# A change to a kernel

A Trainium2 kernel in raw Bass. Each change is traced through the code before it is run; then its result is given, and at the end why.

## The inputs

From the reference program:

~~~python
D_MODEL = 1024
BATCH = 1
SEQ = 512
DEPTH = 1
CHUNK = 64
Q_BLOCK = 128
ROPE_THETA = 10000.0
EPS = 1e-6
GN_EPS = 1e-5
NEG_BIG = -1e30
A_HEADS = 8
A_HEAD_DIM = 64
IDX_HEADS = 8
IDX_DIM = 64
TOPK_MAX = 256
A_WIDTH = A_HEADS * A_HEAD_DIM
R_HEADS = 4
R_QK_DIM = 128
R_V_DIM = 256
R_WIDTH = R_HEADS * R_V_DIM
D_FF = 2816
PLE_DIM = 256
IN_SPLITS = (
    A_HEADS * A_HEAD_DIM,
    A_HEAD_DIM,
    A_HEAD_DIM,
    IDX_HEADS * IDX_DIM,
    IDX_DIM,
    IDX_HEADS,
    R_HEADS * R_QK_DIM,
    R_HEADS * R_QK_DIM,
    R_HEADS * R_V_DIM,
    R_HEADS * R_V_DIM,
    D_MODEL,
    D_MODEL,
)
IN_WIDTH = sum(IN_SPLITS)
N_MIXERS = 4
NORM_EPS = 1e-6
GLA_HEADS = 4
GLA_DK = D_MODEL // 2
GLA_DV = D_MODEL
GLA_RANK = 16
GLA_TAU = 16.0
GLA_CHUNK = 64
GLA_IN = 2 * GLA_DK + 2 * GLA_DV + GLA_RANK
RWKV_HEAD = 64
RWKV_HEADS = D_MODEL // RWKV_HEAD
RWKV_DECAY_RANK = 64
RWKV_A_RANK = 64
RWKV_GATE_RANK = 128
RWKV_GN_EPS = 64e-5
RWKV_SHIFT_MIXES = 6
SB_HEADS = 16
def setup_inputs(seed=0):
    out = dict(first_inputs(seed))
    for name, value in second_inputs(seed + 1).items():
        if name != "x":
            out[name + "_2"] = value
    return out
def setup_inputs(seed=0):
    import zlib
    import numpy as np
    out = dict(_drawn_inputs(seed))
    spreads = {}
    factors = {'ffn1_norm': 3.48,
     'ret_gn': 4.979,
     'ffn2_norm': 3.613,
     'ple_norm': 31.231,
     'l0_gla_out_norm_2': 5.097,
     'l0_norm2_2': 4.155,
     'l0_ffn_conv_b_2': 4.284,
     'final_norm_2': 8.376}
    for name, (base, spread) in spreads.items():
        noise = np.random.default_rng([zlib.crc32(name.encode()), seed]).standard_normal(out[name].shape)
        drawn = base * np.exp(spread * noise) if base else spread * noise
        out[name] = jnp.asarray(drawn.astype(out[name].dtype))
    for name, factor in factors.items():
        out[name] = (out[name] * factor).astype(out[name].dtype)
    return out
~~~

## The kernel

This version passes the check below. Parts that the changes do not touch are left out, as marked.

~~~python
from contextlib import ExitStack
import numpy as np
import concourse.bass as bass
from concourse import mybir
F32 = mybir.dt.float32
F32R = mybir.dt.float32r
I32 = mybir.dt.int32
ALU = mybir.AluOpType
ACT = mybir.ActivationFunctionType
AX_X = mybir.AxisListType.X
P = 128
S = 512
NT = S // P
D = 1024
KD = D // P
FF = 2816
KF = FF // P
CHUNK = 64
TOPK = min(256, S // 4)
TOPK_STEPS = 8
A_HEADS, A_DIM = 8, 64
AVW = A_DIM + A_HEADS
R_HEADS, R_QK, R_V = 4, 128, 256
G_HEADS, G_DK, G_DV, G_RANK, G_TAU = 4, 128, 256, 16, 16.0
# ... lines 25 to 29 left out
RING = 4
BANKS = 4
SLAB = 8 * P
# ... lines 33 to 43 left out
NCOLS = sum(n for _, n in VECTORS)
C_ID, C_MASK, C_INV_A, C_INV_R, C_SGN_A, C_SGN_R, NCONST = 0, P, P + CHUNK, P + CHUNK + 1, P + CHUNK + 2, P + CHUNK + 3, P + CHUNK + 4
# ... lines 46 to 110 left out
        self.first = {}
    def up(self, name):
        self.first[name] = (self.slabs, self.tiles)
# ... lines 114 to 119 left out
        self.first[name] = (self.slabs, self.tiles)
# ... lines 121 to 130 left out
        self.first[name] = (self.slabs, self.tiles)
# ... lines 132 to 139 left out
def layer_program(nc, A, out):
# ... lines 141 to 151 left out
    with ExitStack() as ctx:
        def sb(name, shape, dt=F32, on=ctx):
            return on.enter_context(nc.sbuf_tensor(name, shape, dt))
        def sem(name):
            return ctx.enter_context(nc.semaphore(name))
        w_raw = sb("w_raw", [P, RING, SLAB])
        w_hi = sb("w_hi", [P, RING, SLAB], F32R)
        w_lo = sb("w_lo", [P, RING, SLAB], F32R)
        h = sb("h", [P, KD, S])
        u_hi = sb("u_hi", [P, KD, S], F32R)
        u_lo = sb("u_lo", [P, KD, S], F32R)
        tmp = sb("tmp", [P, 6, S])
        side = sb("side", [P, 2, S])
        ssum = sb("ssum", [P, S])
        rstd = sb("rstd", [P, S])
        ones = sb("ones", [P, P])
        cols = sb("cols", [P, NCOLS])
        consts = sb("consts", [P, NCONST])
# ... lines 170 to 172 left out
        gate_t, up_t, sq = tmp[:, 0:2, :], tmp[:, 2:4, :], tmp[:, 4:6, :]
# ... lines 174 to 211 left out
        with ExitStack() as region:
# ... lines 213 to 215 left out
            with ExitStack() as inner:
                proj = sb("proj", [P, KD, S], F32, inner)
                p_raw = sb("p_raw", [P, 2, S], F32, inner)
                p_hi = sb("p_hi", [P, 2, S], F32R, inner)
                p_lo = sb("p_lo", [P, 2, S], F32R, inner)
# ... lines 221 to 231 left out
        acc = ctx.enter_context(nc.psum_tensor("acc", [P, BANKS, S], F32))
        aux = ctx.enter_context(nc.psum_tensor("aux", [P, 4, S], F32))
        tok_ms, tok_out = aux[:, 0, 16:24], aux[:, 0, 32:40]
        raw_loaded = [sem(f"raw_loaded{i}") for i in range(RING)]
        x_loaded = [sem(f"x_loaded{i}") for i in range(KD)]
        vec_loaded = sem("vec_loaded")
        consts_loaded = sem("consts_loaded")
# ... lines 239 to 243 left out
        hi_ready = sem("hi_ready")
        lo_ready = sem("lo_ready")
        slab_used = sem("slab_used")
        tile_done = sem("tile_done")
        tile_freed = sem("tile_freed")
        u_hi_ready = sem("u_hi_ready")
        u_ready = sem("u_ready")
        sq_ready = sem("sq_ready")
        sq_added = sem("sq_added")
        stat_done = sem("stat_done")
        ms2_ready = sem("ms2_ready")
        diag_ready = sem("diag_ready")
        rstd_spread = sem("rstd_spread")
# ... lines 257 to 259 left out
        dve_step = sem("dve_step")
# ... lines 261 to 263 left out
        hid_ready = sem("hid_ready")
# ... lines 265 to 300 left out
        plain_copied = sem("plain_copied")
# ... lines 302 to 308 left out
        gke_ready = sem("gke_ready")
        gs_done = sem("gs_done")
        gsc_ready = sem("gsc_ready")
        gkv_done = sem("gkv_done")
        gst_ready = sem("gst_ready")
        go_sq = sem("go_sq")
        gon_ready = sem("gon_ready")
# ... lines 316 to 322 stand in the diff
        for s in MIX:
            if s[0] == "rlo":
                split_steps += [(s, 0), (s, 1)]
            elif s[0] in ("attend", "mg"):
                split_steps += [(s, 0)]
        split_steps += [(("gt", c), 0) for c in range(KD)]
        made_steps = [s for s in split_steps if s[0][0] != "attend"]
# ... lines 330 to 334 left out
        for s in attend_steps:
            pt_base[s] = sum(2 * (t[1] + 1) for t in attend_steps[:attend_steps.index(s)])
        FFNS = 3
        def nth(steps, step):
            return steps.index(step)
# ... lines 340 to 358 left out
        def blk(b):
            return slice(b * P, (b + 1) * P)
# ... lines 361 to 364 left out
        def _(sp):
            def load(n, src):
                if n >= RING:
                    sp.wait_ge(lo_ready, n - RING + 1)
                sp.dma_start(w_raw[:, n % RING, 0:plan.width[n]], src).then_inc(raw_loaded[n % RING], 16)
            def load_up(name, w, first=0):
                n0 = plan.first[name][0]
                with sp.Fori(first // RING, 2 * KF // RING) as i:
                    for j in range(RING):
                        sp.wait_ge(lo_ready, i * RING + (n0 + j - RING + 1))
                        sp.dma_start(w_raw[:, (n0 + j) % RING, :], w[i * RING + j]).then_inc(raw_loaded[(n0 + j) % RING], 16)
            def load_down(name, w):
                n0 = plan.first[name][0]
                with sp.Fori(0, 2) as i:
                    for j in range(4 * DOWN_SLABS):
                        width, at = plan.width[n0 + j], (j % DOWN_SLABS) * SLAB
# ... lines 381 to 395 stand in the diff
            mix_end = plan.first["up2"][0]
            loaded = [mix0]
            def load_mix(upto):
                while loaded[0] < min(upto, mix_end):
                    n = loaded[0]
                    load(n, A["w_avw"] if n == avw else A["w_mix"][n - mix0 - (n > avw)])
                    loaded[0] += 1
            load_mix(mix0 + 3)
            sp.wait_ge(tile_done, plan.first["mix"][1])
            sp.dma_start(dec[:, :], A["decay"][0]).then_inc(dec_loaded, 16)
            for step in MIX:
                n, t = plan.first[step]
                load_mix(n + 6)
                if step[0] in ROPE:
                    z = nth(rope_steps, step)
                    half = 64 if step[0] in ("rq", "rk") else 32
                    sp.wait_ge(tile_freed, t + 1)
                    for g in range(P // half):
                        to, of = g * half, (g ^ 1) * half
                        sp.dma_start(up_t[to:to + half, z % 2, :], gate_t[of:of + half, z % 2, :]).then_inc(swapped[z % 2], 16)
                if step == ("rot", "kk"):
                    sp.wait_ge(rope_ready, 1)
                    for rows in (slice(0, 64), slice(64, 128)):
                        sp.dma_start(ikd[rows, :], wts[0:64, 0:S]).then_inc(keys_copied, 16)
                        sp.dma_start(akd[rows, :], wts[64:128, 0:S]).then_inc(keys_copied, 16)
                if step[0] == "ry" and step[1] + 1 < R_HEADS:
                    sp.wait_ge(rw_ready, NT * (step[1] + 1))
                    sp.dma_start(dec[:, :], A["decay"][step[1] + 1]).then_inc(dec_loaded, 16)
            load_up("up2", A["w_up2"])
# ... lines 425 to 428 left out
            sp.wait_ge(tile_done, plan.first["ple"][1])
            sp.dma_start(p_raw[:, :, :], A["pT"]).then_inc(ple_loaded, 16)
# ... lines 431 to 440 left out
            for c in range(KD):
                sp.wait_ge(out_ready, c + 1)
                sp.dma_start(out[c], h[:, c, :]).then_inc(out_stored, 16)
            sp.wait_ge(out_stored, 16 * KD)
        @block.gpsimd
        def _(pool):
# ... lines 447 to 449 left out
            def lo_part(slot, width, count):
                pool.wait_ge(hi_ready, count)
                pool.tensor_tensor(w_lo[:, slot, 0:width], w_raw[:, slot, 0:width], w_hi[:, slot, 0:width].bitcast(F32),
                                   ALU.subtract).then_inc(lo_ready, 1)
            def lo_run(n0, n1):
                rounds = (n1 - n0) // RING
                if rounds:
                    with pool.Fori(0, rounds) as i:
                        for j in range(RING):
                            lo_part((n0 + j) % RING, SLAB, i * RING + (n0 + j + 1))
                for n in range(n0 + rounds * RING, n1):
                    lo_part(n % RING, SLAB, n + 1)
            def lo_down(n0):
                with pool.Fori(0, 2) as i:
                    for j in range(4 * DOWN_SLABS):
                        lo_part((n0 + j) % RING, plan.width[n0 + j], i * (4 * DOWN_SLABS) + (n0 + j + 1))
            def rotate(of):
# ... lines 467 to 473 left out
                    pool.wait_ge(rs_done, NT * of[1])
                if kind == "aq":
                    pool.wait_ge(idx_scored, A_HEADS * len(index_units))
                pool.tensor_tensor(dst, x, cos, ALU.mult)
                pool.wait_ge(swapped[z % 2], 16 * sum(2 if s[0] in ("rq", "rk") else 4 for s in rope_steps[z % 2:z + 1:2]))
                pool.tensor_tensor(y, y, sin, ALU.mult).then_inc(rotated, 1)
                pool.wait_ge(rotated, z + 1)
                pool.tensor_tensor(dst, dst, y, ALU.add).then_inc(rope_ready, 1)
            def at(name):
                return plan.first[name][0]
            lo_run(0, at("down1"))
            lo_down(at("down1"))
            n = at("mix")
            for step in MIX:
                slabs = PROJECTS.get(step[0], (0, 0))[0]
                while n < plan.first[step][0] + slabs + RING and n < at("up2"):
                    lo_part(n % RING, plan.width[n], n + 1)
                    n += 1
                if step[0] == "rv":
                    for i in range(2):
                        pool.wait_ge(mean_ready, 2 * step[1] + i + 1)
                        part, mean = rv[:, step[1] % 2, 2 * i:2 * i + 2, :], v_mean[:, 4 * (step[1] % 2) + 2 * i:4 * (step[1] % 2) + 2 * i + 2]
                        pool.tensor_tensor(part, part, mean.unsqueeze(2).to_broadcast([P, 2, R_V]), ALU.add).then_inc(rv_ready, 1)
                if step[0] == "rlo":
                    for half in range(2):
                        pool.wait_ge(split_hi, nth(split_steps, (step, half)) + 1)
                        c = 2 * step[1] + half
                        pool.tensor_tensor(yr_lo[:, c, :], y_sq[:, half, :], yr_hi[:, c, :].bitcast(F32), ALU.subtract).then_inc(yr_ready, 1)
# ... lines 502 to 510 left out
        def _(act):
            done = [0]
            def hi_part(slot, width, count, used):
# ... lines 514 to 516 left out
                act.activation(w_hi[:, slot, 0:width], w_raw[:, slot, 0:width], ACT.Copy).then_inc(hi_ready, 1)
            def split_slabs(upto):
                while done[0] < min(upto, N):
                    n = done[0]
                    used = None
                    if n >= RING:
                        kind, count = plan.release[n - RING]
                        used = (tile_done if kind == "tile" else slab_used, count)
                    hi_part(n % RING, plan.width[n], load_count(n), used)
                    done[0] += 1
            def norm_chunk(k, c, gain, tile=None):
                if tile is not None:
                    act.wait_ge(tile_freed, tile + 1)
                if gain is not None:
                    act.activation(u_hi[:, c, :], h[:, c, :], ACT.Copy, scale=gain).then_inc(u_hi_ready, 1)
                e = SQ[k] + c
                if e >= 2:
                    act.wait_ge(sq_added, e - 1)
                act.activation(sq[:, e % 2, :], h[:, c, :], ACT.Square).then_inc(sq_ready, 1)
            def root_tok(stat):
                act.wait_ge(stat_done, stat)
                act.activation(tok_root[:, 0:NT], aux[:, 0, 0:NT], ACT.Sqrt, bias=eps[:, 0:1], scale=1.0 / D).then_inc(root_ready, 1)
            def root(k):
                act.wait_ge(stat_done, k + 1)
                act.activation(sq[:, 1, :], aux[:, 0, :], ACT.Sqrt, bias=eps[:, 0:1], scale=1.0 / D).then_inc(root_ready, 1)
            def ffn_up(f, name):
                n0, t0 = plan.first[name]
                def pair(b, i2, i4, split_a, split_b):
# ... lines 545 to 548 left out
                    act.activation(hid_hi[:, i2 + b, :], up_t[:, b, :], ACT.Copy).then_inc(prod_hi, 1)
# ... lines 550 to 561 left out
            def conv_up(f, name):
                n0, t0 = plan.first[name]
                def conv_col(vector, i2, p, part):
                    return cols[:, bass.ds(i2 + (COL[vector] + part * KF + p), 1)]
                def last_tap(part, dst, i2, p):
                    act.wait_ge(tile_freed, i2 * 2 + (t0 + 2 * p + part + 1))
                    act.activation(dst, (z_gate, z_up)[part][:, 2:2 + S], ACT.Identity, scale=conv_col("conv_w2", i2, p, part),
                                   bias=conv_col("conv_b", i2, p, part)).then_inc(conv_tap, 1)
                def hidden_hi(i2, p):
                    act.wait_ge(prod_ready, i2 + (f * KF + p + 1))
                    act.activation(hid_hi[:, i2 + p, :], conv_v, ACT.Copy).then_inc(prod_hi, 1)
# ... lines 573 to 583 left out
                pair(0, 0, lambda: split_slabs(n0 + RING + 1), lambda: split_slabs(n0 + RING + 2), True)
                rounds = KF // 2 - 1
                with act.Fori(0, rounds) as i:
                    for p in (1, 2):
                        def ahead(j):
                            n = n0 + RING + j
                            hi_part(n % RING, SLAB, i * 16 + load_count(n), (tile_done, i * 4 + (t0 + j + 1)))
                        pair(i * 2, p, lambda: ahead(2 * p), lambda: ahead(2 * p + 1))
                done[0] = n0 + RING + 2 * (2 * rounds + 1)
                pair(0, KF - 1, lambda: split_slabs(n0 + RING + 2 * KF - 1), lambda: split_slabs(n0 + RING + 2 * KF))
                hidden_hi(0, KF - 1)
            def ffn_down(name, k, gain):
                n0, t0 = plan.first[name]
                for m in range(KD):
                    if m < KD - 1:
                        split_slabs(n0 + DOWN_SLABS * (m + 1) + RING)
                    norm_chunk(k, m, gain(m), t0 + m)
                    if name == "down2" and m == KD - 1:
                        split_slabs(plan.first["ple"][0] + 2)
# ... lines 603 to 609 stand in the diff
                        table(m - 1)
            def table(i):
                dst, scale = TABLES[i][2:]
                act.wait_ge(angle_ready, i + 1)
                act.activation(dst, gate_t[:, 1, :], ACT.Sin, scale=1.0 if scale is None else consts[:, scale:scale + 1]).then_inc(table_ready, 1)
            def split_to_hi(step, half, dst, src):
                act.wait_ge(split_in, nth(made_steps, (step, half)) + 1)
# ... lines 617 to 634 stand in the diff
            ffn_down("down1", 1, lambda m: col("mix_norm", m))
            root_tok(2)
            for step in MIX:
                kind = step[0]
                n, t = plan.first[step]
                if kind in GATES:
                    split_slabs(n + PROJECTS[kind][0] + RING)
# ... lines 642 to 649 left out
                elif kind == "index":
                    nk = (step[1] + 1) * P
                    for hd in range(2 * step[2], 2 * step[2] + 2):
# ... lines 653 to 656 left out
                        act.activation(sq[:, j % 2, 0:nk], aux[:, 2 + j % 2, 0:nk], ACT.Relu, scale=A_DIM ** -0.5).then_inc(idx_relu, 1)
# ... lines 658 to 675 left out
                elif kind == "attend":
                    b = step[1]
                    for g in range(2 * (b + 1)):
                        gg = pt_base[step] + g
                        act.wait_ge(pt_done, gg + 1)
                        act.activation(pt[:, gg % 2, :], aux[:, gg % 2, :], ACT.Copy).then_inc(pt_ready, 1)
                    act.wait_ge(tile_freed, t + 1)
                    act.activation(ya_hi[:, :, blk(b)], tmp[:, 0, :].rearrange("p (c q) -> p c q", c=4), ACT.Copy).then_inc(split_hi, 1)
# ... lines 684 to 728 left out
            for step in GLA:
# ... lines 730 to 752 left out
                elif kind == "gsc":
# ... lines 754 to 757 left out
                    act.activation(gket[:, :, :], aux[:, 3, :].rearrange("p (a b) -> p a b", a=NT), ACT.Copy).then_inc(gke_ready, 1)
                elif kind == "gout":
                    r = step[1]
                    for tt in range(NT):
# ... lines 762 to 764 left out
                        act.activation(sq[:, tt % 2, 0:G_DV], go[:, r, tt, :], ACT.Square,
# ... lines 766 to 776 left out
                split_slabs(n + PROJECTS.get(kind, (0, 0))[0] + RING)
            root(9)
            conv_up(2, "up3")
            ffn_down("down3", 6, lambda m: None)
            root(10)
        @block.vector
        def _(dve):
            step_no = [0]
            def link(ins):
                step_no[0] += 1
                ins.then_inc(dve_step, 1)
                dve.wait_ge(dve_step, step_no[0])
            def col(name, c):
                return cols[:, COL[name] + c:COL[name] + c + 1]
            def norm_chunk(k, c, gain):
                if gain is not None:
# ... lines 793 to 809 stand in the diff
            def newton(dst, x, root):
                link(dve.reciprocal(root, root))
                link(dve.tensor_tensor(x, x, root, ALU.mult))
                link(dve.tensor_tensor(x, x, root, ALU.mult))
                link(dve.tensor_scalar(x, x, -0.5, 1.5, ALU.mult, ALU.add))
                return dve.tensor_tensor(dst, x, root, ALU.mult)
            def rstd_of_norm(roots, count):
                dve.wait_ge(root_ready, roots)
                inverse_root(rstd[:, :], aux[:, 0, :], 1.0 / D, NORM_EPS, sq[:, 0, :], sq[:, 1, :]).then_inc(rstd_ready, 1)
                dve.wait_ge(rstd_ready, count)
            def spread_diag(i, tok):
                return dve.tensor_tensor(sq[:, i, :].rearrange("p (a b) -> p a b", a=NT), ident.unsqueeze(1).to_broadcast([P, NT, P]),
                                         tok.unsqueeze(2).to_broadcast([P, NT, P]), ALU.mult)
            def rstd_by_token(roots, count, k):
                dve.wait_ge(root_ready, roots)
                link(inverse_root(tok_out[:, 0:NT], aux[:, 0, 0:NT], 1.0 / D, NORM_EPS, tok_ms[:, 0:NT], tok_root[:, 0:NT]))
                spread_diag(0, tok_out[:, 0:NT]).then_inc(diag_ready, 1)
                dve.tensor_copy(rstd_tok[:, :], tok_out[:, 0:NT])
                dve.wait_ge(rstd_spread, SPREAD.index(k) + 1)
                dve.tensor_copy(rstd[:, :], aux[:, 1, :]).then_inc(rstd_ready, 1)
                dve.wait_ge(rstd_ready, count)
            def ffn_up(f, name):
                t0 = plan.first[name][1]
                with dve.Fori(0, KF // 2) as i:
                    for b in range(2):
                        dve.wait_ge(tile_done, i * 4 + (t0 + 2 * b + 1))
                        dve.tensor_tensor(gate_t[:, b, :], acc[:, (t0 + 2 * b) % BANKS, :], rstd[:, :], ALU.mult).then_inc(tile_freed, 1)
                        dve.wait_ge(tile_done, i * 4 + (t0 + 2 * b + 2))
                        dve.tensor_tensor(up_t[:, b, :], acc[:, (t0 + 2 * b + 1) % BANKS, :], rstd[:, :], ALU.mult).then_inc(tile_freed, 1)
                        dve.wait_ge(gate_act, i * 2 + (GATES_FFN[f] + b + 1))
                        dve.wait_ge(tile_freed, i * 4 + (t0 + 2 * b + 2))
                        dve.tensor_tensor(up_t[:, b, :], gate_t[:, b, :], up_t[:, b, :], ALU.mult).then_inc(prod_ready, 1)
                        dve.wait_ge(prod_hi, i * 2 + (f * KF + b + 1))
                        dve.tensor_tensor(hid_lo[:, i * 2 + b, :], up_t[:, b, :], hid_hi[:, i * 2 + b, :].bitcast(F32),
                                          ALU.subtract).then_inc(hid_ready, 1)
            def conv_up(f, name):
                t0 = plan.first[name][1]
# ... lines 847 to 850 left out
                def evict(part, i2, p):
                    c = 2 * p + part
                    dve.wait_ge(tile_done, i2 * 2 + (t0 + c + 1))
                    if p:
                        dve.wait_ge(conv_done, i2 * 2 + (c - 1))
                    dve.tensor_tensor((z_gate, z_up)[part][:, 2:2 + S], acc[:, (t0 + c) % BANKS, :], rstd[:, :], ALU.mult).then_inc(tile_freed, 1)
                def taps(part, y, i2, p):
                    z, c = (z_gate, z_up)[part], 2 * p + part
                    dve.wait_ge(conv_tap, i2 * 2 + (c + 1))
                    dve.scalar_tensor_tensor(y, z[:, 1:1 + S], conv_col("conv_w1", i2, p, part), y, ALU.mult, ALU.add).then_inc(conv_step, 1)
                    dve.wait_ge(conv_step, i2 * 2 + (c + 1))
                    dve.scalar_tensor_tensor(y, z[:, 0:S], conv_col("conv_w0", i2, p, part), y, ALU.mult, ALU.add).then_inc(conv_done, 1)
                def product(i2, p):
                    dve.wait_ge(gate_act, i2 + (GATES_FFN[f] + p + 1))
                    dve.wait_ge(conv_done, i2 * 2 + (2 * p + 2))
                    if p:
                        dve.wait_ge(hid_ready, i2 + (2 * KF + 2 + p))
                    dve.tensor_tensor(conv_v, y_gate[p % 2], y_up, ALU.mult).then_inc(prod_ready, 1)
                def hidden_lo(i2, p):
                    dve.wait_ge(prod_hi, i2 + (f * KF + p + 1))
                    dve.tensor_tensor(hid_lo[:, i2 + p, :], conv_v, hid_hi[:, i2 + p, :].bitcast(F32), ALU.subtract).then_inc(hid_ready, 1)
# ... lines 872 to 888 left out
            def table(i):
                inv, quarter = TABLES[i][:2]
                angle, turns = gate_t[:, 1, :], rstd[:, :]
                if i == 0:
                    dve.wait_ge(pos_loaded, 16)
                    dve.wait_ge(consts_loaded, 16)
                else:
                    dve.wait_ge(table_ready, i)
                link(dve.tensor_scalar(angle, gate_t[:, 0, :].bitcast(I32), consts[:, inv:inv + 1], None, ALU.mult))
                link(dve.tensor_scalar(turns.bitcast(I32), angle, 1.0 / TWO_PI, quarter, ALU.mult, ALU.add))
                link(dve.tensor_copy(turns, turns.bitcast(I32)))
                for part in (PI_A, PI_B, PI_C):
                    link(dve.scalar_tensor_tensor(angle, turns, -part, angle, ALU.mult, ALU.add))
                link(dve.tensor_scalar(angle, angle, quarter * TWO_PI, PI_MAX, ALU.add, ALU.min))
                dve.tensor_scalar(angle, angle, -PI_MAX, None, ALU.max).then_inc(angle_ready, 1)
            def ffn_down(name, k, gain, half):
                t0 = plan.first[name][1]
                for m in range(KD):
                    dve.wait_ge(tile_done, t0 + m + 1)
                    dve.scalar_tensor_tensor(h[:, m, :], acc[:, (t0 + m) % BANKS, :], half, h[:, m, :],
                                             ALU.mult, ALU.add).then_inc(tile_freed, 1)
                    norm_chunk(k, m, gain(m))
                    if name == "down1" and m < len(TABLES):
                        table(m)
            def lo_part(step, half, dst, src, hi):
                dve.wait_ge(split_hi, nth(split_steps, (step, half)) + 1)
                dve.tensor_tensor(dst, src, hi.bitcast(F32), ALU.subtract).then_inc(split_ready, 1)
            dve.wait_ge(vec_loaded, 16)
            for c in range(KD):
# ... lines 918 to 924 stand in the diff
            dve.wait_ge(table_ready, 4)
            dve.tensor_copy(cos_r[:, :], up_t[:, 0, :])
            link(dve.tensor_copy(sin_r[:, :], up_t[:, 1, :]))
            for step in MIX:
                kind = step[0]
                n, t = plan.first[step]
                bank = acc[:, t % BANKS, :]
                if kind in PROJECTS:
                    dve.wait_ge(tile_done, t + 1)
# ... lines 934 to 940 left out
                elif kind == "rv":
                    v = rv[:, step[1] % 2, :, :]
                    for i in range(2):
                        dve.wait_ge(tile_done, t + i + 1)
                        part = v[:, 2 * i:2 * i + 2, :]
                        dve.tensor_tensor(part, acc[:, (t + i) % BANKS, :].rearrange("p (a b) -> p a b", a=2),
# ... lines 947 to 961 left out
                elif kind == "index":
# ... lines 963 to 965 left out
                    for hd in range(2 * step[2], 2 * step[2] + 2):
# ... lines 967 to 969 left out
                        if hd == 0:
                            dve.tensor_scalar(score, sq[:, j % 2, 0:nk], w, None, ALU.mult).then_inc(idx_added, 1)
                        else:
                            dve.wait_ge(idx_added, j)
                            dve.scalar_tensor_tensor(score, sq[:, j % 2, 0:nk], w, score, ALU.mult, ALU.add).then_inc(idx_added, 1)
# ... lines 975 to 1035 left out
                elif kind == "attend":
# ... lines 1037 to 1039 left out
                    lo_part(step, 0, ya_lo[:, :, blk(b)], tmp[:, 0, :].rearrange("p (c q) -> p c q", c=4), ya_hi[:, :, blk(b)])
                elif kind == "wa":
                    if step[1]:
                        dve.wait_ge(split_ready, nth(lo_steps, (("mg", step[1] - 1), 0)) + 1)
                    for i in range(2):
                        dve.wait_ge(tile_done, t + i + 1)
                        dve.tensor_copy(gate_t[:, i, :], acc[:, (t + i) % BANKS, :]).then_inc(tile_freed, 1)
# ... lines 1047 to 1049 left out
                elif kind == "mg":
# ... lines 1051 to 1055 left out
                    dve.tensor_tensor(x, x, branch_b[m % 4], ALU.add).then_inc(split_in, 1)
                    lo_part(step, 0, mg_lo[:, m, :], x, mg_hi[:, m, :])
                elif kind == "wout":
                    m = step[1]
                    dve.tensor_tensor(h[:, m, :], bank, h[:, m, :], ALU.add).then_inc(tile_freed, 1)
                    norm_chunk(2, m, col("ffn2_norm", m))
            rstd_of_norm(7, 3)
            ffn_up(1, "up2")
            ffn_down("down2", 3, lambda m: col("ple_norm", m), 0.5)
            link(dve.tensor_tensor(small[:, 48:48 + KD], cols[:, COL["final_norm"]:COL["final_norm"] + KD],
                                   cols[:, COL["l0_norm1"]:COL["l0_norm1"] + KD], ALU.mult))
            link(dve.tensor_tensor(gain_sq, cols[:, COL["final_norm"]:COL["final_norm"] + KD],
                                   cols[:, COL["final_norm"]:COL["final_norm"] + KD], ALU.mult))
# ... lines 1069 to 1075 stand in the diff
                gate = aux[:, 2 + m % 2, :]
                link(dve.tensor_tensor(gate, gate, proj[:, m, :], ALU.mult))
                dve.tensor_tensor(h[:, m, :], h[:, m, :], gate, ALU.add).then_inc(h_updated, 1)
            def gla_lo(c):
                dve.wait_ge(u_hi_ready, KD * 4 + c + 1)
                dve.scalar_tensor_tensor(u_lo[:, c, :], h[:, c, :], small[:, 48 + c:49 + c], u_hi[:, c, :].bitcast(F32),
                                         ALU.mult, ALU.subtract).then_inc(u_ready, 1)
            def ple_squares(m):
                dve.wait_ge(sq_ready, SQ[4] + m + 1)
                if m == 0:
                    dve.tensor_copy(aux[:, 0, :], sq[:, 0, :])
                    dve.tensor_scalar(aux[:, 1, :], sq[:, 0, :], gain_sq[:, 0:1], None, ALU.mult).then_inc(sq_added, 1)
                else:
                    dve.wait_ge(sq_added, SQ[4] + m)
                    total, total2 = (ssum[:, :], ssum2) if m == KD - 1 else (aux[:, 0, :], aux[:, 1, :])
                    dve.tensor_tensor(total, aux[:, 0, :], sq[:, m % 2, :], ALU.add)
                    dve.scalar_tensor_tensor(total2, sq[:, m % 2, :], gain_sq[:, m:m + 1], aux[:, 1, :], ALU.mult, ALU.add).then_inc(sq_added, 1)
            for step in PLE_STEPS:
                n, t = plan.first[step]
                if step[0] == "pgate":
# ... lines 1096 to 1099 left out
                    dve.wait_ge(tile_done, t + 1)
                    dve.tensor_tensor(gate_t[:, m % 2, :], acc[:, t % BANKS, :], rstd[:, :], ALU.mult).then_inc(tile_freed, 1)
# ... lines 1102 to 1107 left out
                else:
                    for i in range(4):
                        dve.wait_ge(tile_done, t + i + 1)
                        dve.tensor_copy(proj[:, 4 * step[1] + i, :], acc[:, (t + i) % BANKS, :]).then_inc(tile_freed, 1)
# ... lines 1112 to 1123 left out
            link(dve.tensor_scalar(a_tok, aux[:, 0, 0:NT], 1.0 / D, NORM_EPS, ALU.mult, ALU.add))
            link(dve.tensor_scalar(small[:, 12:12 + NT], a_tok, NORM_EPS, None, ALU.mult))
            dve.scalar_tensor_tensor(x_tok, aux[:, 0, NT:2 * NT], 1.0 / D, small[:, 12:12 + NT], ALU.mult, ALU.add).then_inc(ms2_ready, 1)
            dve.wait_ge(root_ready, 10)
            link(newton(tok_out, tok_ms, tok_root))
            spread_diag(0, tok_out[:, 0:NT])
            spread_diag(1, tok_out[:, NT:2 * NT]).then_inc(diag_ready, 1)
            dve.tensor_copy(rstd_tok[:, :], tok_out[:, 0:NT])
            keep = ssum
            link(dve.memset(keep[:, :], 1.0))
            link(dve.memset(keep[:, 0:S:CHUNK], 0.0))
            dve.wait_ge(rstd_spread, 3)
            link(dve.tensor_copy(rstd[:, :], aux[:, 1, :]))
            dve.tensor_copy(gres, aux[:, 2, :]).then_inc(rstd_ready, 1)
            dve.wait_ge(rstd_ready, 5)
            for step in GLA:
                kind = step[0]
                n, t = plan.first[step]
                bank = acc[:, t % BANKS, :]
                if kind in PROJECTS:
                    dve.wait_ge(tile_done, t + 1)
                if kind == "alow":
                    dve.tensor_tensor(alow_t[0:G_RANK, :], bank[0:G_RANK, :], rstd[0:G_RANK, :], ALU.mult).then_inc(tile_freed, 1)
                elif kind == "alpha":
                    for c in range(G_HEADS):
                        dve.wait_ge(tile_done, t + c + 1)
                        dve.tensor_scalar(gcum[:, c, :], acc[:, (t + c) % BANKS, :], col("b_alpha", c), None, ALU.add).then_inc(tile_freed, 1)
                    dve.memset(gsc[:, :, :], 0.0)
                elif kind == "cum":
                    for c in range(G_HEADS):
                        dve.wait_ge(al_ln, 2 * G_HEADS + c + 1)
                        link(dve.scalar_tensor_tensor(tmp[:, c, :], gcum[:, c, :], 0.0, tmp[:, c, :], ALU.min, ALU.subtract))
                        dve.tensor_tensor_scan(gcum[:, c, :], keep[:, :], tmp[:, c, :], 0.0, ALU.mult, ALU.add).then_inc(al_ready, 1)
# ... lines 1157 to 1161 left out
                elif kind == "gv":
                    for i in range(2):
                        dve.wait_ge(tile_done, t + i + 1)
                        dve.tensor_tensor(gvt[:, step[1] % 2, 2 * i:2 * i + 2, :], acc[:, (t + i) % BANKS, :].rearrange("p (a b) -> p a b", a=2),
                                          rstd_tok[:, 2 * i:2 * i + 2].unsqueeze(2).to_broadcast([P, 2, G_DV]), ALU.mult).then_inc(tile_freed, 1)
                elif kind == "gpre":
# ... lines 1168 to 1170 left out
                    dve.tensor_tensor(up_t[:, 0, :].rearrange("p (n c) -> p n c", c=CHUNK), cum[:, :, CHUNK - 1:CHUNK].to_broadcast([P, S // CHUNK, CHUNK]),
                                      cum, ALU.subtract).then_inc(gd_ready, 1)
# ... lines 1173 to 1233 left out
        def _(pe):
# ... lines 1235 to 1238 left out
            def slabs_ready(n):
                pe.wait_ge(lo_ready, n + 1)
# ... lines 1241 to 1249 left out
            def sums(k):
                pe.wait_ge(sq_added, SQ[k + 1])
                claim(0)
                if k in SPREAD:
                    for i, total in enumerate((ssum, ssum2) if k == 4 else (ssum,)):
                        for tt in range(NT):
                            last = pe.matmul(aux[:, 0, i * NT + tt:i * NT + tt + 1], total[:, blk(tt)], ones[:, 0:1], start=True, stop=True)
                else:
                    last = pe.matmul(aux[:, 0, :], ones[:, :], ssum[:, :], start=True, stop=True)
                last.then_inc(stat_done, 1)
                for bank in range(3):
                    free_when[bank] = (rstd_ready, k + 1)
            def spread(k):
                pe.wait_ge(diag_ready, SPREAD.index(k) + 1)
                for i in range(2 if k == 4 else 1):
                    last = pe.matmul(aux[:, 1 + i, :], ones[:, :], sq[:, i, :], start=True, stop=True)
                last.then_inc(rstd_spread, 1)
            def fm_tile(t, blocks, x_hi, x_lo, ready=None, between=None, used=None):
                o = free_bank(t)
                seen = None
                for k, (n, b) in enumerate(blocks):
                    if n != seen:
                        slabs_ready(n)
                        seen = n
                    if ready is not None:
                        pe.wait_ge(*ready(k))
                    if between is not None and k == 6:
                        between()
                    last = mm3(o, (n % RING, blk(b)), x_hi[:, k, :], x_lo[:, k, :], k == 0, k == len(blocks) - 1)
                    if used is not None and k < KD - 1:
                        last.then_inc(used, 1)
                last.then_inc(tile_done, 1)
            def token_tiles(t, n, width, per_tile, per_slab, between=None):
                for i in range(NT // per_tile):
                    free_bank(t + i)
                    for tt in range(i * per_tile, (i + 1) * per_tile):
                        if between is not None and tt in between:
                            between[tt]()
                        o = acc[:, (t + i) % BANKS, (tt % per_tile) * width:(tt % per_tile + 1) * width]
                        for k in range(KD):
                            slot = (n + k // per_slab) % RING
                            columns = slice((k % per_slab) * width, (k % per_slab + 1) * width)
                            slabs_ready(n + k // per_slab)
                            pe.matmul(o, u_lo[:, k, blk(tt)], w_hi[:, slot, columns], start=k == 0, stop=False)
# ... lines 1294 to 1304 stand in the diff
                        pe.wait_ge(lo_ready, i * RING + (n0 + j + 1))
                        pe.wait_ge(tile_freed, i * RING + (t0 + j - BANKS + 1))
                        for b in range(KD):
                            last = mm3(acc[:, (t0 + j) % BANKS, :], ((n0 + j) % RING, blk(b)), u_hi[:, b, :], u_lo[:, b, :], b == 0, b == KD - 1)
                        last.then_inc(tile_done, 1)
            def ffn_down(f, name):
                n0, t0 = plan.first[name]
                with pe.Fori(0, 2) as i:
                    for m in range(4):
                        o = acc[:, (t0 + m) % BANKS, :]
                        pe.wait_ge(tile_freed, i * 4 + (t0 + m - BANKS + 1))
                        for k in range(KF):
                            j = DOWN_SLABS * m + k // 8
                            if k % 8 == 0:
                                pe.wait_ge(lo_ready, i * (4 * DOWN_SLABS) + (n0 + j + 1))
                            if k == 0 or k >= KF - 4:
                                pe.wait_ge(hid_ready, HIDDEN[f] - KF + max(k + 1, KF - 4))
                            last = mm3(o, ((n0 + j) % RING, blk(k % 8)), hid_hi[:, k, :], hid_lo[:, k, :], k == 0, k == KF - 1)
                            if k % 8 == 7:
                                last.then_inc(slab_used, 1)
                        last.then_inc(tile_done, 1)
# ... lines 1326 to 1329 left out
            for step in MIX:
# ... lines 1331 to 1335 left out
                elif kind == "avw":
                    o = free_bank(t)
                    slabs_ready(n)
                    for k in range(KD):
                        if k == 6:
                            spread(1)
                        last = mm3(o[0:AVW, :], (n % RING, slice(k * AVW, (k + 1) * AVW)), u_hi[:, k, :], u_lo[:, k, :], k == 0, k == KD - 1)
                    last.then_inc(tile_done, 1)
                elif kind == "avt":
                    pe.wait_ge(tile_freed, plan.first[("avw",)][1] + 1)
                    pe.wait_ge(consts_loaded, 16)
                    claim(3)
                    for tt in range(NT):
                        last = pe.transpose(aux[:, 3, tt * AVW:(tt + 1) * AVW], y_sq[0:AVW, 0, blk(tt)], ident[0:AVW, 0:AVW])
                    last.then_inc(avt_done, 1)
# ... lines 1351 to 1374 left out
                elif kind == "ry":
# ... lines 1376 to 1379 left out
                    for jt in range(NT):
                        pe.wait_ge(rw_ready, NT * r + jt + 1)
                        nq = S - jt * P
                        for half in range(2):
                            last = pe.matmul(aux[:, half, jt * P:S], rv[:, r % 2, jt, blk(half)], wts[:, wts_at[jt]:wts_at[jt] + nq],
# ... lines 1385 to 1404 left out
                elif kind == "attend":
# ... lines 1406 to 1408 left out
                    def turn(g):
# ... lines 1410 to 1413 left out
                        for i in range(4):
                            last = pe.transpose(aux[:, (base + g) % 2, blk(i)], probs_of(b, 2 * i + parity)[:, blk(kt)], ident)
# ... lines 1416 to 1419 left out
                    for g, (parity, kt) in enumerate(groups):
# ... lines 1421 to 1423 left out
                        last = pe.matmul(o[64 * parity:64 * parity + 64, :], avt[:, kt, 0:A_DIM], pt[:, (base + g) % 2, :],
# ... lines 1425 to 1449 left out
            for step in GLA:
                kind = step[0]
                n, t = plan.first[step]
                if kind == "alow":
                    o = free_bank(t)
                    slabs_ready(n)
                    for k in range(KD):
                        pe.wait_ge(u_ready, KD * 4 + k + 1)
                        last = mm3(o[0:G_RANK, :], (n % RING, slice(k * G_RANK, (k + 1) * G_RANK)), u_hi[:, k, :], u_lo[:, k, :], k == 0, k == KD - 1)
# ... lines 1459 to 1469 left out
                elif kind == "gsc":
# ... lines 1471 to 1473 left out
                    for tt in range(NT):
                        last = pe.transpose(aux[:, 3, blk(tt)], up_t[:, 1, blk(tt)], ident)
# ... lines 1476 to 1478 left out
                    for tt in range(NT):
                        for e in range(2):
                            tok = slice(tt * P + e * CHUNK, tt * P + (e + 1) * CHUNK)
                            last = pe.matmul(aux[e * CHUNK:(e + 1) * CHUNK, 2, tt * CHUNK:(tt + 1) * CHUNK], gki[:, tok], gqd[:, tok], start=True, stop=True)
# ... lines 1483 to 1495 left out
                elif kind == "gout":
                    r = step[1]
                    pe.wait_ge(gsc_ready, r + 1)
                    for tt in range(NT):
# ... lines 1500 to 1502 left out
                        last = pe.matmul(o, gsc[:, tt, :], gvt[:, r % 2, tt, :], start=True, stop=True)
                        for e in range(2):
                            c = 2 * tt + e
                            if c:
                                pe.wait_ge(gst_ready, 7 * r + c)
                                last = pe.matmul(o[e * CHUNK:(e + 1) * CHUNK, :], gqd[:, c * CHUNK:(c + 1) * CHUNK], gst[:, c - 1, :],
# ... lines 1509 to 1511 left out
                elif kind == "gt":
# ... lines 1513 to 1515 left out
                    for tt in range(NT):
                        last = pe.transpose(aux[:, 2 + c % 2, blk(tt)], go[:, c // 2, tt, blk(c % 2)], ident)
# ... lines 1518 to 1535 left out
def _shape_constants():
    consts = np.zeros((P, NCONST), np.float32)
# ... lines 1538 to 1550 left out
def kernel(**inputs):
# ... lines 1552 to 1554 left out
    consts, decay = _shape_constants()
# ... lines 1556 to 1593 left out
    vectors = {"ffn1_norm": a["ffn1_norm"], "mix_norm": a["mix_norm"], "ret_gn": a["ret_gn"], "ffn2_norm": a["ffn2_norm"],
# ... lines 1595 to 1619 left out
    feeds, A = {}, {}
    for name, v in arrays.items():
        v = np.ascontiguousarray(v)
        feeds[f"in_{name}"] = v
        A[name] = nc.dram_tensor(f"in_{name}", v.shape, mybir.dt.from_np(v.dtype), kind="ExternalInput").ap()
# ... lines 1625 to 1628 left out
~~~

## The check

Each version is built for the chip and then run in the instruction-level simulator with its race detector on. The run must end, and the outputs must be finite and agree with the reference within bounds. A version can fail by a data race, a semaphore race, a deadlock, NaN or inf, wrong values, a read of memory that it has not written, or a refusal by the build. The simulator fills memory that was never written with NaN and refuses most reads of bytes that still belong to an earlier tile.

## Change 1, to the kernel above

~~~diff
--- before.py
+++ after.py
@@ -316,7 +316,7 @@
         gt_done = sem("gt_done")
         branch_b = [gated_b[:, :], side[:, 0, :], side[:, 1, :], ssum[:, :]]
         SQ = [0, 8, 16, 24, 32, 40, 48, 56]
-        SPREAD = [1, 3, 4]
+        SPREAD = [0, 1, 3, 4]
         rope_steps = [s for s in MIX if s[0] in ROPE]
         gate_steps = [s[1:] if s[0] == "gate" else s for s in MIX + PLE_STEPS + GLA if s[0] in ("rg", "gate", "pgate", "gr")]
         split_steps = []
@@ -381,15 +381,14 @@
                         sp.wait_ge(lo_ready, i * (4 * DOWN_SLABS) + (n0 + j - RING + 1))
                         sp.dma_start(w_raw[:, (n0 + j) % RING, 0:width],
                                      w[i * 4 + j // DOWN_SLABS][:, at:at + width]).then_inc(raw_loaded[(n0 + j) % RING], 16)
+            sp.dma_start(cols[:, :], A["vectors"]).then_inc(vec_loaded, 16)
             load(0, A["w_up1"][0])
-            sp.dma_start(cols[:, :], A["vectors"]).then_inc(vec_loaded, 16)
-            for c in range(KD):
-                sp.dma_start(h[:, c, :], A["xT"][c]).then_inc(x_loaded[c], 16)
-                if c == 3:
-                    load(1, A["w_up1"][1])
+            sp.wait_ge(x_loaded[1], 16)
+            load(1, A["w_up1"][1])
+            sp.dma_start(consts[:, :], A["consts"]).then_inc(consts_loaded, 16)
+            sp.wait_ge(x_loaded[5], 16)
             for n in range(2, RING):
                 load(n, A["w_up1"][n])
-            sp.dma_start(consts[:, :], A["consts"]).then_inc(consts_loaded, 16)
             load_up("up1", A["w_up1"], RING)
             load_down("down1", A["w_down1"])
             mix0, avw = plan.first["mix"][0], plan.first[("avw",)][0]
@@ -603,7 +602,7 @@
                         act.wait_ge(ple_loaded, 16)
                         for c in range(2):
                             act.activation(p_hi[:, c, :], p_raw[:, c, :], ACT.Copy).then_inc(p_split, 1)
-                            act.activation(aux[:, 2 + c, :], p_raw[:, c, :], ACT.Copy).then_inc(plain_copied, 1)
+                            act.activation(aux[:, 1 + c, :], p_raw[:, c, :], ACT.Copy).then_inc(plain_copied, 1)
                     if m == KD - 1:
                         split_slabs(n0 + DOWN_SLABS * (m + 1) + RING)
                     if name == "down1" and 1 <= m <= len(TABLES):
@@ -617,18 +616,21 @@
                 act.activation(dst, src, ACT.Copy).then_inc(split_hi, 1)
             def col(name, c):
                 return cols[:, COL[name] + c:COL[name] + c + 1]
+            for c in range(KD):
+                act.dma_start(h[:, c, :], A["xT"][c]).then_inc(x_loaded[c], 16)
             split_slabs(1)
             act.wait_ge(vec_loaded, 16)
             for c in range(KD):
                 act.wait_ge(x_loaded[c], 16)
                 act.activation(u_hi[:, c, :], h[:, c, :], ACT.Copy, scale=col("ffn1_norm", c)).then_inc(u_hi_ready, 1)
-            split_slabs(2)
+                if c == 1:
+                    split_slabs(2)
             for c in range(KD):
                 norm_chunk(0, c, None)
-                if c in (3, 7):
+                if c in (1, 4):
                     split_slabs(3 + c // 4)
             act.wait_ge(consts_set, 3)
-            root(0)
+            root_tok(1)
             ffn_up(0, "up1")
             act.wait_ge(hid_ready, KF)
             act.dma_start(gate_t[:, 0, :].bitcast(I32), A["positions"]).then_inc(pos_loaded, 16)
@@ -793,17 +795,17 @@
                     u_lo_chunk(k, c, gain)
                 e = SQ[k] + c
                 dve.wait_ge(sq_ready, e + 1)
-                add_squares(ssum, e, c == 0)
+                add_squares(e, c == 0, e + 1 == SQ[k + 1] - (k == 6))
             def u_lo_chunk(k, c, gain):
                 dve.wait_ge(u_hi_ready, KD * k + c + 1)
                 dve.scalar_tensor_tensor(u_lo[:, c, :], h[:, c, :], gain, u_hi[:, c, :].bitcast(F32),
                                          ALU.mult, ALU.subtract).then_inc(u_ready, 1)
-            def add_squares(total, e, first):
+            def add_squares(e, first, last):
                 if first:
-                    dve.tensor_copy(total[:, :], sq[:, e % 2, :]).then_inc(sq_added, 1)
+                    dve.tensor_copy(aux[:, 3, :], sq[:, e % 2, :]).then_inc(sq_added, 1)
                 else:
                     dve.wait_ge(sq_added, e)
-                    dve.tensor_tensor(total[:, :], total[:, :], sq[:, e % 2, :], ALU.add).then_inc(sq_added, 1)
+                    dve.tensor_tensor(ssum[:, :] if last else aux[:, 3, :], aux[:, 3, :], sq[:, e % 2, :], ALU.add).then_inc(sq_added, 1)
             def inverse_root(dst, ms, scale, epsilon, x, root):
                 link(dve.tensor_scalar(x, ms, scale, epsilon, ALU.mult, ALU.add))
                 return newton(dst, x, root)
@@ -918,7 +920,8 @@
                 u_lo_chunk(0, c, col("ffn1_norm", c))
             for c in range(KD):
                 norm_chunk(0, c, None)
-            rstd_of_norm(1, 1)
+            dve.wait_ge(consts_loaded, 16)
+            rstd_by_token(1, 1, 0)
             ffn_up(0, "up1")
             ffn_down("down1", 1, lambda m: col("mix_norm", m), 0.5)
             rstd_by_token(2, 2, 1)
@@ -1069,7 +1072,7 @@
             for c in range(2):
                 dve.wait_ge(p_split, c + 1)
                 dve.wait_ge(plain_copied, c + 1)
-                dve.tensor_tensor(p_lo[:, c, :], aux[:, 2 + c, :], p_hi[:, c, :].bitcast(F32), ALU.subtract).then_inc(hid_ready, 1)
+                dve.tensor_tensor(p_lo[:, c, :], aux[:, 1 + c, :], p_hi[:, c, :].bitcast(F32), ALU.subtract).then_inc(hid_ready, 1)
             rstd_by_token(8, 4, 3)
             def ple_add(m):
                 dve.wait_ge(gate_act, gates_before(("pgate", m)) + 1)
@@ -1294,11 +1297,42 @@
                             pe.matmul(o, u_hi[:, k, blk(tt)], w_lo[:, slot, columns], start=False, stop=False)
                             last = pe.matmul(o, u_hi[:, k, blk(tt)], w_hi[:, slot, columns], start=False, stop=k == KD - 1)
                     last.then_inc(tile_done, 1)
+            def first_tiles():
+                def high(t, c):
+                    pe.matmul(acc[:, t, :], w_hi[:, t, blk(c)], u_hi[:, c, :], start=c == 0, stop=False)
+                def low_x(t, c):
+                    pe.matmul(acc[:, t, :], w_hi[:, t, blk(c)], u_lo[:, c, :], start=False, stop=False)
+                def low_w(t, c):
+                    return pe.matmul(acc[:, t, :], w_lo[:, t, blk(c)], u_hi[:, c, :], start=False, stop=c == KD - 1)
+                pe.wait_ge(hi_ready, 1)
+                for c in range(KD):
+                    pe.wait_ge(u_hi_ready, c + 1)
+                    high(0, c)
+                    pe.wait_ge(u_ready, c + 1)
+                    low_x(0, c)
+                    if c == 4:
+                        pe.wait_ge(hi_ready, 2)
+                    if c >= 4:
+                        high(1, 2 * (c - 4))
+                        high(1, 2 * (c - 4) + 1)
+                slabs_ready(0)
+                for c in range(KD):
+                    last = low_w(0, c)
+                last.then_inc(tile_done, 1)
+                for c in range(KD):
+                    low_x(1, c)
+                slabs_ready(1)
+                for c in range(KD):
+                    last = low_w(1, c)
+                last.then_inc(tile_done, 1)
             def ffn_up(k, name):
                 n0, t0 = plan.first[name]
-                for j in range(RING):
-                    fm_tile(t0 + j, [(n0 + j, b) for b in range(KD)], u_hi, u_lo, (lambda c: (u_ready, KD * k + c + 1)) if j == 0 else None)
-                    if j == (1 if k == 0 else 0):
+                if k == 0:
+                    first_tiles()
+                for j in range(2 if k == 0 else 0, RING):
+                    fm_tile(t0 + j, [(n0 + j, b) for b in range(KD)], u_hi, u_lo, (lambda c: (u_ready, KD * k + c + 1)) if j == 0 else None,
+                            (lambda: spread(0)) if k == 0 and j == 3 else None)
+                    if j == (2 if k == 0 else 0):
                         sums(k)
                 with pe.Fori(1, 2 * KF // RING) as i:
                     for j in range(RING):
~~~

### Trace

1. Hunks in order.
 - `SPREAD` gains 0: ordinals used on `diag_ready` and `rstd_spread`.
 - SP queue: `cols` first, `h` loads removed, waits on `x_loaded[1]` and `x_loaded[5]`, `consts` earlier.
 - ACT `ffn_down`: plain copies of `p_raw` move from `aux` banks 2, 3 to 1, 2.
 - ACT start: issues the eight `h` loads, moves `split_slabs`, and `root(0)` becomes `root_tok(1)`.
 - DVE `add_squares`: running sum in `aux[:, 3, :]`, last sum into `ssum`.
 - DVE start: waits `consts_loaded`, uses `rstd_by_token(1, 1, 0)`.
 - DVE `p_lo` reads `aux` banks 1, 2.
 - PE: `first_tiles` for tiles 0, 1; `sums(0)` after j == 2; `spread(0)` inside j == 3.

2. Start-up loads. Can SP and ACT wait on each other? ACT issues all eight `h` loads before any wait, so `x_loaded[1]` and `x_loaded[5]` arrive regardless of SP. SP sends `cols` and slab 0 without a wait, so ACT passes `split_slabs(1)` and `vec_loaded`. `split_slabs(2)` after c == 1 needs slab 1, sent once `x_loaded[1]` is 16. Slabs 2 and 3 follow `x_loaded[5]`. Each load has its own semaphore or ring slot, and the slots 0 to 3 are fresh. No cycle.

3. ACT splits in the norm loop: c == 1 gives `split_slabs(3)`, c == 4 gives `split_slabs(4)`. `done` runs 1, 2, 3, 4 as before. `norm_chunk` waits `sq_added >= e - 1`, met by DVE, which needs only `sq_ready` there. It advances.

4. `first_tiles`. Banks 0 and 1 of `acc` are used for t = 0, 1. For c = 0: `high(0,0)` with start, after `hi_ready >= 1` and `u_hi_ready >= 1`; then `low_x(0,0)` after `u_ready >= 1`. For c = 4: `hi_ready >= 2`, then `high(1,0)`, `high(1,1)`; for c = 7, `high(1,6)`, `high(1,7)`. Those chunks lie at or below c, so `u_hi` is written. The two groups lie in different banks, so the start of one does not clear the bits of the other; the Trainium skill limits a clear to the 2 KiB bank. `low_w` follows `slabs_ready(0)` or `slabs_ready(1)`. `tile_done` rises to 1 after tile 0's last matmul and 2 after tile 1's; matmuls complete in program order. Sound.

5. Does `spread(0)` hang PE? It stands in tile j == 3 before k = 6 and needs `diag_ready >= 1`. That needs DVE past `root_ready >= 1`, from `root_tok(1)`, which needs `stat_done >= 1`, from `sums(0)` after j == 2. `sums(0)` needs `sq_added >= 8`, which ACT and DVE reach without tile 3. The chain closes. `ident` is in `consts`, and `dve.wait_ge(consts_loaded, 16)` precedes `spread_diag`.

6. Bank 3 as running sum. Each addition has `aux[:, 3, :]` and `sq` as inputs: one PSUM input, one SBUF, fp32, legal for DVE. `dve.wait_ge(sq_added, e)` orders consecutive additions. For k = 0: e = 0 copies, e = 1 to 6 stay in bank 3, e = 7 has e + 1 == 8 and writes `ssum`. `sums(0)` reads `ssum` after 8. For k = 1, the later PE write to bank 3 ("avt") waits the `tile_freed` of "avw", an eviction DVE runs after those sums.

7. The plain copies. In "down2", ACT writes banks 1 and 2 while DVE sums k = 3 in bank 3, so the move avoids that clash. `p_lo` waits `plain_copied >= c + 1`. `spread(3)` then writes bank 1 only after `diag_ready`, which DVE raises after the `p_lo` reads and several linked steps. Closed.

8. For k = 6 the term `- (k == 6)` makes e = 54 the one that writes `ssum`; e = 55, if it goes through `norm_chunk`, would write bank 3 instead. The DVE tail and the PE tail that consume it are left out, so nothing is decided here.

9. Who counts on the ordinals of `SPREAD`? `spread(k)` waits `diag_ready >= SPREAD.index(k) + 1`, and each call ends in `last.then_inc(rstd_spread, 1)`. Ordinals now: k = 0 gives 1, k = 1 gives 2, k = 3 gives 3, k = 4 gives 4. `rstd_by_token` uses `SPREAD.index(k) + 1` too, so k = 3 waits for 3, consistently. `diag_ready` for k = 4 is the fourth increment, also consistent.

10. The k = 4 case on DVE does not go through `rstd_by_token`. It issues `spread_diag(1, ...).then_inc(diag_ready, 1)`, then copies `rstd_tok`, sets `keep`, and then `dve.wait_ge(rstd_spread, 3)`. This literal is unchanged. With the old list [1, 3, 4] it was k = 4's own ordinal. Now DVE had already passed `rstd_spread >= 3` in `rstd_by_token(8, 4, 3)`, so the wait holds at once, whatever PE has done.

11. What follows the dead wait: `link(dve.tensor_copy(rstd[:, :], aux[:, 1, :]))` and `dve.tensor_copy(gres, aux[:, 2, :])`. PE's `spread(4)` writes `aux[:, 1 + i, :]` for i = 0, 1: the same banks 1 and 2, all partitions. PE starts once `diag_ready >= 4`. Does another line order PE's writes before DVE's reads? Between `diag_ready` and the reads DVE has only `link` waits on its own `dve_step` and that literal. Does one order the reads before the writes? `spread` waits `diag_ready` only, raised before the reads. So write and read are unordered in both directions, on every schedule. The Trainium skill on PSUM also says a TensorE write and a VectorE read in one bank and quadrant at once raise a collision error.

12. Consequence beside the race: `rstd` and `gres` could take stale sums, since bank 1 held the second sum of squares. That is finite and would show only after the race detector has met the pair of accesses. Monotone increments of `rstd_spread` come from PE alone in order, so this is no ambiguous semaphore; the wait is merely too low.

13. Weighing. The start-up changes hold on the printed lines: loads, `first_tiles`, `spread(0)` and the bank moves close. The k = 6 ending rests on left-out lines and lies later. The certain fault is the unchanged literal 3, which leaves the reads of `aux` banks 1 and 2 unordered with the matmuls of `spread(4)`. The expected outcome is a data race reported there.

Verdict before the run: it fails with a data race (chance of passing: 3 in 100).

### Result

The version failed with a data race.

~~~text
PsumBankConflict: PSUM bank conflict (core 0): DVE READ(aux) and the earlier PE WRITE(aux) both use PSUM bank 5, partitions 0-31, and nothing orders them: the earlier instruction is PE instruction #5613 and engine DVE is only synchronized with PE instructions through #5564.
Prior Instruction I-9284 :  PE Matmult wait:S[diag_ready]>=4 out=[dt.float32@aux_set+512:[[2048, 128], [1, 512]]] in=[dt.float32@tmp_set+2048:[[3072, 128], [1, 512]], dt.float32@ones_set:[[128, 128], [1, 128]]] start_tensor_calc=True stop_tensor_calc=True tile_size=(128, 128) tile_position=(0, 0) 
Current Instruction I-4419 : DVE TensorCopy wait:S[rstd_spread]>=3 out=[dt.float32@rstd_set:[[512, 128], [1, 512]]] in=[dt.float32@aux_set+512:[[2048, 128], [1, 512]]]  update:S[dve_step]++1
~~~

## Trying a fix

Steps 10 and 11 found this: I-4419 is the `rstd` copy behind `rstd_spread>=3`, and I-9284 is the matmul of `spread(4)` behind `diag_ready>=4`, both in `aux` bank 1, PSUM bank 5. The wait must count the fourth increment; deriving it from `SPREAD` supplies that.

~~~diff
--- before.py
+++ after.py
@@ -1136,5 +1136,5 @@
             link(dve.memset(keep[:, :], 1.0))
             link(dve.memset(keep[:, 0:S:CHUNK], 0.0))
-            dve.wait_ge(rstd_spread, 3)
+            dve.wait_ge(rstd_spread, SPREAD.index(4) + 1)
             link(dve.tensor_copy(rstd[:, :], aux[:, 1, :]))
             dve.tensor_copy(gres, aux[:, 2, :]).then_inc(rstd_ready, 1)
~~~

`SPREAD.index(4) + 1` is 4, and the fourth `rstd_spread` increment sits on the last matmul of `spread(4)`, so both `aux` reads follow both writes. PE needs only `diag_ready >= 4`, raised before the wait, so no deadlock arises there. The remaining risk is a fault hidden behind this one: the k = 6 sum that ends at e = 54, or bank 3 in GLA, both resting on left-out lines. A pass is likelier than not. Chance of passing: 86 in 100.

The patched version gave wrong values.

~~~text
output 0 (1, 512, 1024): relative error 6.945e-02 (under 2e-2 is asked for); farthest at (0, 284, 72): 35.50503921508789 for 32.425621032714844
~~~

### A second try, on top of the first

No race is reported now, so the first fault is gone, and a second one that it hid shows: an error of 6.945e-02 in the output. Step 8 left it open. For k = 6, `SQ[k + 1] - (k == 6)` is 55, so e = 54 writes `ssum` with seven chunks, and e = 55 adds its squares into `aux[:, 3, :]` instead. The printed `sums` waits `sq_added` 56 and multiplies only `ssum`. With chunks alike, the root is short by 7/8 and the output grows by sqrt(8/7), about 1.069; 35.505 over 32.426 is 1.095 at the farthest token. The final norm likely uses this sum. The term the change added must go, so that e = 55 ends the sum.

~~~diff
--- before.py
+++ after.py
@@ -796,5 +796,5 @@
                 e = SQ[k] + c
                 dve.wait_ge(sq_ready, e + 1)
-                add_squares(e, c == 0, e + 1 == SQ[k + 1] - (k == 6))
+                add_squares(e, c == 0, e + 1 == SQ[k + 1])
             def u_lo_chunk(k, c, gain):
                 dve.wait_ge(u_hi_ready, KD * k + c + 1)
~~~

With the term gone, e = 54 stays in bank 3 and e = 55 writes all eight chunks to `ssum`, before the `sq_added` count of 56 that `sums(6)` waits for. Counts and other norms do not change. The remaining risk is a left-out tail that adds the last squares itself, which the printed `sums` and the size of the error speak against, or a smaller error hidden under this one. A pass is likely. Chance of passing: 92 in 100.

The patched version passed the check.

The pass bears out both patches: with the first alone the run gave wrong values without a race, and with both it passed (not run on a chip). Both cure. The second gives up the `(k == 6)` ending; a matmul of the last squares in `sums` could be another place to mend.

"the root is short by 7/8" is false: with chunks alike the mean square falls to 7/8 and the root to sqrt(7/8). That e = 55 goes through `norm_chunk` on DVE and that the final norm uses this sum rests on left-out lines; the two runs support it.

## Why change 1 failed

Two rules decide. By the code's semaphore arithmetic, a wait orders a reader after its producer only if its count includes that producer's increment or one ordered after it. Before the change `SPREAD` was `[1, 3, 4]`, so the literal 3 was the ordinal of k = 4, and the wait covered both `aux` copies.

A sum must also be complete where its consumer reads it. Before the change every addition of `add_squares` went into `ssum`, so whichever chunk came last was counted. Once the total moves to `ssum` at one chosen index, that index has to be the last, unless the consumer adds the rest itself. A count of added chunks does not show where the last one was written, and the order was sound, so only the comparison with the reference could show the loss.

A chip is exposed to the race too (not run): the Trainium skill's PSUM page says a TensorE write beside a VectorE read in one bank and quadrant raises `PSUM_COLLISION` and mostly gives wrong data; a read before the write gets stale bytes.

The trace in hindsight. The forecast of a data race was right. Steps 10 and 11 decided it, after step 9 recounted the ordinals.

Step 12 is false in "`rstd` and `gres` could take stale sums": on the printed lines bank 2 last held a `gate` product. Its "bank 1 held the second sum of squares" is short too: bank 1 stops at m = 6, the full total going to `ssum2`.

Step 8's arithmetic holds (56 - 1 = 55, so e = 54), but "nothing is decided here" was too cautious, and step 13's "The certain fault" named one of two. The unchanged tail does need all eight chunks in `ssum`: with the race mended the run gave wrong values, and the patched version, in which e = 55 writes `ssum`, passed. The tail itself is left out, but `sums` and the printed `ffn_down("down3", 6, lambda m: None)` already pointed that way.

To carry over. When an entry is inserted into a list whose positions give semaphore counts, recompute every wait on those semaphores, including literals that bypass the list, and check that each still counts its own producer's increment or one ordered after it. When a running sum gets a separate last step, check for each case that this step is the last one its consumer needs, or that the consumer adds what comes after it.
